# A change to a kernel

A Trainium2 kernel in raw Bass. Each change is traced through the code before it is run; then its result is given, and at the end why.

## The inputs

From the reference program:

~~~python
D_MODEL = 1024
BATCH = 1
SEQ = 128
DEPTH = 1
DEC_BATCH = 1
DEC_SEQ = 512
PAST_LEN = 256
GRID_W = 64
CONV_WIDTH = 512
CONV_K = 3
NA_HEADS = 8
NA_HEAD_DIM = 64
NA_WIDTH = NA_HEADS * NA_HEAD_DIM
WIN_H = 8
WIN_W = 16
COL_BLOCK = 16
COL_BAND = 32
PEER_HEADS = 8
PEER_KEY_DIM = 256
N_KEYS = 128
N_EXPERTS = N_KEYS * N_KEYS
PEER_TOPK = 16
PEER_BLOCK = 128
LN_EPS = 1e-5
NEG_INF = -1e30
ALPHA = (2 * DEPTH) ** 0.25
BETA = (8 * DEPTH) ** -0.25
IN_COLS = 3 * CONV_WIDTH + 3 * NA_WIDTH + 2 * D_MODEL
IN_SPLITS = (CONV_WIDTH, 2 * CONV_WIDTH, 3 * CONV_WIDTH,
             3 * CONV_WIDTH + NA_WIDTH, 3 * CONV_WIDTH + 2 * NA_WIDTH,
             3 * CONV_WIDTH + 3 * NA_WIDTH, 3 * CONV_WIDTH + 3 * NA_WIDTH + D_MODEL)
kernel_name = "hybrid_flow_shortconv_natten_peer_step"
_drawn_inputs = setup_inputs
def setup_inputs(seed: int = 0) -> dict:
    key = jax.random.key(seed)
    ks = jax.random.split(key, 24)
    def nrm(k, shape, s):
        return jax.random.normal(k, shape, jnp.float32) * s
    cache_shape = (DEC_BATCH, DEPTH, PAST_LEN, NA_HEADS, NA_HEAD_DIM)
    return {
        'x_prompt': nrm(ks[0], (BATCH, SEQ, D_MODEL), 1.0),
        'x_sample': nrm(ks[1], (DEC_BATCH, DEC_SEQ, D_MODEL), 1.0),
        'cache_k': nrm(ks[2], cache_shape, 1.0),
        'cache_v': nrm(ks[3], cache_shape, 1.0),
        'c': nrm(ks[4], (DEC_BATCH, D_MODEL), 1.0),
        'c_ctx': nrm(ks[5], (D_MODEL,), 1.0),
        'w_ada': nrm(ks[6], (DEPTH, D_MODEL, 6 * D_MODEL), 0.5 * D_MODEL ** -0.5),
        'b_ada': nrm(ks[7], (DEPTH, 6 * D_MODEL), 0.02),
        'w_in': nrm(ks[8], (DEPTH, D_MODEL, IN_COLS), D_MODEL ** -0.5),
        'conv_w': nrm(ks[9], (DEPTH, CONV_K, CONV_WIDTH), CONV_K ** -0.5),
        'w_conv_out': nrm(ks[10], (DEPTH, CONV_WIDTH, D_MODEL), CONV_WIDTH ** -0.5),
        'w_na_out': nrm(ks[11], (DEPTH, NA_WIDTH, D_MODEL), NA_WIDTH ** -0.5),
        'rpb': nrm(ks[12], (DEPTH, NA_HEADS, 2 * WIN_H - 1, 2 * WIN_W - 1), 0.1),
        'w_o': nrm(ks[13], (DEPTH, D_MODEL, D_MODEL), BETA * D_MODEL ** -0.5),
        'ln1_g': 1.0 + nrm(ks[14], (DEPTH, D_MODEL), 0.02),
        'ln1_b': nrm(ks[15], (DEPTH, D_MODEL), 0.02),
        'w_query': nrm(ks[16], (DEPTH, D_MODEL, PEER_HEADS * PEER_KEY_DIM), D_MODEL ** -0.5),
        'sub_keys': nrm(ks[17], (DEPTH, PEER_HEADS, 2, N_KEYS, PEER_KEY_DIM // 2), (PEER_KEY_DIM // 2) ** -0.5),
        'expert_u': nrm(ks[18], (DEPTH, N_EXPERTS, D_MODEL), D_MODEL ** -0.5),
        'expert_v': nrm(ks[19], (DEPTH, N_EXPERTS, D_MODEL), BETA),
        'ln2_g': 1.0 + nrm(ks[20], (DEPTH, D_MODEL), 0.02),
        'ln2_b': nrm(ks[21], (DEPTH, D_MODEL), 0.02),
    }
def setup_inputs(seed=0):
    import zlib
    import numpy as np
    out = dict(_drawn_inputs(seed))
    spreads = {}
    factors = {'cache_k': 7.762, 'cache_v': 6.773, 'rpb': 64.0, 'ln2_g': 8.702, 'ln2_b': 8.108}
    for name, (base, spread) in spreads.items():
        noise = np.random.default_rng([zlib.crc32(name.encode()), seed]).standard_normal(out[name].shape)
        drawn = base * np.exp(spread * noise) if base else spread * noise
        out[name] = __import__('jax').numpy.asarray(drawn.astype(out[name].dtype))
    for name, factor in factors.items():
        out[name] = (out[name] * factor).astype(out[name].dtype)
    return out
~~~

## The kernel

This version passes the check below. Parts that the changes do not touch are left out, as marked.

~~~python
from contextlib import ExitStack
import numpy as np
import concourse.bass as bass
from concourse import mybir
ALU = mybir.AluOpType
ACT = mybir.ActivationFunctionType
AX = mybir.AxisListType.X
F32 = mybir.dt.float32
U32 = mybir.dt.uint32
P = 128
D = 1024
KD = D // P
CTX, LAT = 128, 512
NT = CTX + LAT
TILES = NT // P
SECTIONS = ((0, CTX), (CTX, LAT))
GRID_W, ROWS = 64, 8
PAST = 256
HEADS, HD = 8, 64
WIN_W, COL_BLOCK, COL_BAND = 16, 16, 32
WIDE = COL_BLOCK + COL_BAND
BLOCKS = GRID_W // COL_BLOCK
RPB_H, RPB_W = 15, 31
PEER_HEADS, TOPK, NKEYS = 8, 16, 128
HK = PEER_HEADS * TOPK
CAND = TOPK * TOPK
GROUP = 8
GROUPS = HK // GROUP
SCALE = HD ** -0.5
ALPHA = 2.0 ** 0.25
EPS = 1e-5
NEG = -1e30
LOWEST = -3.0e38
HALF = 512
MERGE = ("gconv", "gna", "branch")
WSLOTS = 3
SUMMED_LATE = (3, 4)
QUAD = P // 4
LAG = 2
BAND_START = [min(max(j * COL_BLOCK - WIN_W // 2, 0), GRID_W - COL_BAND) for j in range(BLOCKS)]
MASK_OF = [0, 1, 1, 2]
def window_mask():
    m = np.zeros((P, 3, COL_BAND), np.float32)
    for j in (0, 1, 3):
        for p in range(P):
            q = j * COL_BLOCK + p % COL_BLOCK
            start = min(max(q - WIN_W // 2, 0), GRID_W - WIN_W)
            cols = BAND_START[j] + np.arange(COL_BAND)
            m[p, MASK_OF[j], (cols < start) | (cols >= start + WIN_W)] = NEG
    return m.reshape(P, 3 * COL_BAND)
def weight_loads():
    loads = [("ada", g) for g in range(4)]
    for n, g in enumerate(PROJ):
        loads.append(("in", g))
        if n < 4:
            loads += [("ada", 4 + 2 * n), ("ada", 5 + 2 * n)]
    loads.append(("in", 5))
    for s in range(2):
        for hf in range(2):
            loads += [("gconv", s, hf), ("gna", s, hf), ("branch", s, hf)]
        loads += [("out", s, 0), ("out", s, 1)]
        loads += [("query", s, g) for g in range(4)]
    return loads
PROJ = (0, 2, 1, 3, 4)
def mod_adds(g):
    return g + 1 if g < 4 else g + 2
def units():
    out = [("ctx", b, 0, 0) for b in range(2)]
    out += [("lat", hp, j, par) for hp in range(HEADS // 2) for j in range(BLOCKS) for par in range(2)]
    return out
UNITS = units()
NU = len(UNITS)
def exps_upto(n):
    return 4 * (n + 1) if n < 2 else 8 + (n - 1)
def outputs_upto(n):
    return n + 1 if n < 2 else 2 + (n - 1) // 2
def out_block(n):
    return n if n < 2 else 2 + (n - 2) // 2
def backbone(nc, x_prompt, x_sample, xT, ck_T, cache_v, c_T, w_ada, b_ada, w_in, convw_T, w_conv_out,
             w_na_out, rpb_rows, w_o, ln1_g, ln1_b, w_query, sub_keys_T, expert_u, expert_v, ln2_g, ln2_b,
             ident_in, mask_in, iota_in, pickrow_in,
             y_prompt, y_sample, new_k, new_v):
    mods_d = nc.dram_tensor("mods_d", (2, 6 * D), F32, kind="Internal").ap()
    x1_d = nc.dram_tensor("x1_d", (NT, D), F32, kind="Internal").ap()
    u2_d = nc.dram_tensor("u2_d", (NT, D), F32, kind="Internal").ap()
    def rows(prompt, sample, e):
        return prompt[0] if e == 0 else sample[0, (e - 1) * P:e * P, :]
    with ExitStack() as ctx:
        def sem(name):
            return ctx.enter_context(nc.semaphore(name))
        arena = ctx.enter_context(nc.sbuf_tensor("arena", [P, 53184], F32))
        psum = ctx.enter_context(nc.psum_tensor("psum", [P, 8 * HALF], F32))
        def bank(b, n=1):
            return psum[:, b * HALF:(b + n) * HALF]
        def at(off, *shape):
            n = int(np.prod(shape))
            v = arena[:, off:off + n]
            if len(shape) == 2:
                v = v.rearrange("p (a b) -> p a b", b=shape[1])
            if len(shape) == 3:
                v = v.rearrange("p (a b c) -> p a b c", b=shape[1], c=shape[2])
            return v
        W = [at(4096 * i, KD, HALF) for i in range(WSLOTS)] + [at(31744, KD, HALF)]
        UR = [at(12288 + 1024 * i, D) for i in range(GROUP)]
        UT = at(20480, KD, NT)
        Aq, Bk, Cy = at(25600, 4, NT), at(28160, 4, NT), at(30720, 4, NT)
        YNA = [at(33280, 4, CTX), at(33792, 4, LAT)]
        CT = at(33280, 4, NT)
        VB = at(35840, 2 * BLOCKS, HALF)
        MODS = at(35840, 6 * D)[0:2, :]
        CK = at(39936, 4, PAST)
        CV = at(40960, 2, HALF)
        WB = at(41984, HEADS, ROWS, WIDE)
        SK = at(45056, 2 * PEER_HEADS, NKEYS)
        V = at(17408, TILES, HALF)
        KTOK = at(19968, HALF)
        S = [[at(12288 + HALF * i, HALF) for i in range(2)], [at(8192 + HALF * i, HALF) for i in range(3)]]
        PT = [[at(13312 + HALF * i, HALF) for i in range(2)], [at(10240 + HALF * i, HALF) for i in range(2)]]
        PRM = [[at(12288 + 1024 * i, D) for i in range(5)],
               [at(35840 + 1024 * i, D) for i in range(5)]]
        XB = [at(17408, D), at(43008, D)]
        SG = [at(35328, 2, CTX), at(44032, 2, LAT)]
        MT = [at(33792, KD, CTX), at(25600, KD, LAT)]
        QT = [[at(o + 4 * P * i, 4, P) for i in range(2)] for o in (34816, 25600)]
        XR = [at(18432, D)] + [at(40960 + 1024 * (e % 2), D) for e in range(1, TILES)]
        U2 = [at(19456, D)] + [at(29696 + 1024 * (e % 2), D) for e in range(1, TILES)]
        CANDS = [at(12288 if e == 0 else 29696, PEER_HEADS, CAND) for e in range(TILES)]
        EQ = [at(14336 if e == 0 else 40960, PEER_HEADS, CAND) for e in range(TILES)]
        LATE = {e: at(35840 + 2048 * i, 4, HALF) for i, e in enumerate(SUMMED_LATE)}
        VR = [UR] + [[at(1024 * i, D) for i in range(GROUP)]] * (TILES - 1)
# ... lines 131 to 133 left out
        YR = [at(33792 + 1024 * i, D) for i in range(2)]
        small = [47104]
        def keep(*shape):
            v = at(small[0], *shape)
            small[0] += int(np.prod(shape))
            return v
        VAL = [keep(2 * PEER_HEADS * TOPK)] + [at(27648 + 256 * i, 2 * PEER_HEADS * TOPK) for i in range(TILES - 1)]
        IDXS = [keep(2 * PEER_HEADS * TOPK).bitcast(U32)] + [at(28672 + 256 * i, 2 * PEER_HEADS * TOPK).bitcast(U32)
                                                             for i in range(TILES - 1)]
        SW = keep(4, NKEYS)
        IDN, ZERO, PICKROW = keep(P), keep(HALF), keep(QUAD, QUAD)
        IDXF = keep(2 * PEER_HEADS * TOPK)
        EID, EIDF = [keep(HK).bitcast(U32) for _ in range(2)], [keep(HK) for _ in range(2)]
        EIDT = [keep(P).bitcast(U32) for _ in range(2)]
        WT = [keep(P) for _ in range(2)]
        GATE, WTOK, DOTS = [keep(HK) for _ in range(2)], keep(HK), [keep(HK) for _ in range(2)]
        WCOL = [keep(4, QUAD), keep(4, QUAD)]
        DOT, NUM = keep(GROUP), [keep(GROUP).bitcast(U32) for _ in range(2)]
        MODT, CONVW, MASK, IOTA = keep(16, 2), keep(4, 3), keep(3, COL_BAND), keep(TOPK)
        CT2, SIL = keep(KD, 2), keep(KD, 2)
        NMAX, RSUM, RINV = keep(3, 4), keep(3, 4), keep(3, 4)
        STAT, MV, RSTD = keep(12), keep(2), keep(2)
        SMAX, TOPS, GSUM = keep(HK), keep(PEER_HEADS, TOPK), keep(PEER_HEADS)
        POS, PA, AF, BF = keep(HK).bitcast(U32), keep(HK).bitcast(U32), keep(HK), keep(HK)
        assert small[0] <= 53184, small[0]
        w_land = [sem(f"w_land{i}") for i in range(WSLOTS + 1)]
        part_land = [[sem(f"{kind}_land{c}") for c in range(4)] for kind in MERGE]
        consts_in, x_in, bias_in, ctx_in = sem("consts_in"), sem("x_in"), sem("bias_in"), sem("ctx_in")
        bada_in, keys_in = sem("bada_in"), sem("keys_in")
        silu_step, ada_done, mod_added, modt_done, modt_ready = (
            sem("silu_step"), sem("ada_done"), sem("mod_added"), sem("modt_done"), sem("modt_ready"))
        u_ready, mods_out = sem("u_ready"), sem("mods_out")
        proj_done, proj_out, conv_step = sem("proj_done"), sem("proj_out"), sem("conv_step")
# ... lines 167 to 190 left out
        loads = weight_loads()
        slot_of, before, last, counts, landed = {}, {}, {}, [0] * (WSLOTS + 1), {}
        for n, key in enumerate(loads):
# ... lines 194 to 201 left out
        def freed_by(key):
            kind = key[0]
            if kind == "ada":
                return ada_done, key[1] + 1
            if kind == "in":
                return proj_done, 4 * (PROJ.index(key[1]) + 1) if key[1] != 5 else 20 + TILES
            if kind in MERGE:
                return merge_done if kind == "branch" else gates_done, 8 * key[1] + 4 * key[2] + 4
            if kind == "out":
                return wo_done, 1 if key[1] == 0 else TILES
            return q_done, key[2] + 1
        def weights(pe, key):
            pe.wait_ge(w_land[slot_of[key]], landed[key])
            return W[slot_of[key]]
        def merge_weights(pe, kind, s, hf, c):
            if hf == 0:
                return weights(pe, (kind, s, 0))
            pe.wait_ge(part_land[MERGE.index(kind)][c], (32 if kind == "branch" else 16) * (s + 1))
            return W[slot_of[kind, s, 1]]
        def s_buf(n):
            return S[0][n] if n < 2 else S[1][n % 3]
        def pt_buf(n):
            return PT[0][n] if n < 2 else PT[1][n % 2]
        def w_cols(w, c0, n=HALF):
            return w[:, c0:c0 + n].rearrange("(k p) n -> p k n", p=P)
        def all_stored(eng):
            for i in range(2):
                eng.wait_ge(store_out[i], 32 * len(range(i, TILES, 2)))
# ... lines 230 to 232 left out
            def load_u2(e):
                if e >= 3:
                    sp.wait_ge(u_free, HK * (e - 1) + GROUP)
                sp.dma_start(U2B[e], u2_d[e * P:(e + 1) * P, :]).then_inc(u2_in[e % 2], 16)
# ... lines 237 to 276 left out
            def load_x1(e):
                if e >= 2:
                    sp.wait_ge(fin_step, FIN * (e - 1))
                sp.dma_start(X1B[e % 2], x1_d[e * P:(e + 1) * P, :]).then_inc(x1_in[e % 2], 16)
            def second_gate(s):
                sp.dma_start(PRM2[0], mods_d[s:s + 1, 5 * D:6 * D].partition_broadcast(P)).then_inc(prm2_in, 16)
            def store_y(e):
                sp.wait_ge(fin_step, FIN * (e + 1))
                sp.dma_start(rows(y_prompt, y_sample, e), YR[e % 2]).then_inc(y_out[e % 2], 16)
# ... lines 286 to 305 left out
            sp.wait_ge(cache_out, 32)
        @block.gpsimd
        def _(pool):
            pool.dma_start(CT2, c_T).then_inc(consts_in, 16)
            pool.dma_start(IDN, ident_in).then_inc(consts_in, 16)
            pool.dma_start(MODS, b_ada[0:1, :].partition_broadcast(2)).then_inc(bada_in, 16)
            for k in range(KD):
                pool.dma_start(UT[:, k, :], xT[k * P:(k + 1) * P, :]).then_inc(x_in, 16)
            pool.dma_start(CONVW, convw_T).then_inc(consts_in, 16)
            pool.dma_start(MASK, mask_in.rearrange("p (a b) -> p a b", b=COL_BAND)).then_inc(consts_in, 16)
            pool.dma_start(IOTA, iota_in).then_inc(consts_in, 16)
            pool.dma_start(SK, sub_keys_T).then_inc(keys_in, 16)
            pool.dma_start(PICKROW, pickrow_in.partition_broadcast(P)).then_inc(pick_in, 16)
            length = rpb_rows.shape[1]
            for r in range(ROWS):
                for h in range(HEADS):
                    src = bass.AP(rpb_rows.tensor, h * RPB_H * RPB_W + (ROWS - 1 - r) * RPB_W,
                                  [[length, COL_BLOCK], [RPB_W, ROWS], [1, WIDE]])
                    pool.dma_start(WB[r * COL_BLOCK:(r + 1) * COL_BLOCK, h], src).then_inc(bias_in, 16)
            pool.wait_ge(mod_added, 14)
            pool.dma_start(mods_d, MODS).then_inc(mods_out, 16)
            pool.wait_ge(mods_out, 16)
            for t in range(2):
                pool.dma_start(CV[:, t, :], cache_v[0, 0, t * P:(t + 1) * P].rearrange("t h d -> t (h d)")
                               ).then_inc(ctx_in, 16)
            for c in range(4):
                pool.dma_start(CK[:, c, :], ck_T[c * P:(c + 1) * P, :]).then_inc(ctx_in, 16)
            pool.wait_ge(proj_out, 20 + TILES)
            for j in range(BLOCKS):
                for i in range(ROWS):
                    p0 = (i % 2) * GRID_W + BAND_START[j]
# ... lines 337 to 340 left out
            pool.dma_start(new_k[0, 0].rearrange("t h d -> t (h d)"), KTOK).then_inc(cache_out, 16)
            def fetch(side, table, b0, source, slots):
                own = slice(b0, b0 + 4)
                pool.tensor_copy(NUM[side][:, own], source).then_inc(num_ready, 1)
                pool.wait_ge(num_ready, 1)
                pool.sem_clear(num_ready)
                for b in range(b0, b0 + 4):
                    land = (u_land, v_land)[side][b]
                    pool.indirect_dma_start(slots[b], None, table[0], bass.IndirectOffsetOnAxis(
                        ap=NUM[side][:, b:b + 1], axis=0)).then_inc(land, 16)
            def stretch(n, u=None, v=None):
                with pool.Fori(0, n) as g:
                    for b0 in (0, 4):
                        if u:
                            e, g0 = u
                            pool.wait_ge(u_free, GROUP * g + (HK * e + GROUP * g0 + b0 + 4))
                            fetch(0, expert_u, b0, EID[e % 2][:, bass.ds(GROUP * g + (GROUP * g0 + b0), 4)], UR)
                        if v:
# ... lines 359 to 366 left out
            def routed(e):
                pool.wait_ge(pick_step, PICKS * (e + 1))
# ... lines 369 to 390 left out
        def _(pe):
            def ada(g):
                w = weights(pe, ("ada", g))
                if g >= 2:
                    pe.wait_ge(mod_added, mod_adds(g - 2))
                for k in range(KD):
                    mm = pe.matmul(bank(6 + g % 2)[0:2, :], SIL[:, k, :], w[:, k, :], start=k == 0, stop=k == KD - 1)
                mm.then_inc(ada_done, 1)
            def project(n):
                w = weights(pe, ("in", PROJ[n]))
                for c in range(4):
                    i = 4 * n + c
                    if i >= 2:
                        pe.wait_ge(proj_out, i - 1)
                    for k in range(KD):
                        for hf in range(2):
                            mm = pe.matmul(bank(2 * (i % 2) + hf)[:, 0:NT // 2], w[:, k, c * P:(c + 1) * P],
                                           UT[:, k, hf * (NT // 2):(hf + 1) * (NT // 2)],
                                           start=k == 0, stop=k == KD - 1)
                    mm.then_inc(proj_done, 1)
            pe.wait_ge(silu_step, 2)
            for g in range(4):
                ada(g)
            pe.wait_ge(mod_added, 5)
            pe.wait_ge(consts_in, 80)
            for m in range(16):
                mm = pe.transpose(bank(5)[:, 2 * m:2 * m + 2], MODS[:, m * P:(m + 1) * P], IDN[0:2, 0:2])
            mm.then_inc(modt_done, 1)
            pe.wait_ge(u_ready, 16)
            for n in range(5):
                project(n)
                if n < 4:
                    ada(4 + 2 * n)
                    ada(5 + 2 * n)
            w = weights(pe, ("in", 5))
            for t in range(TILES):
                pe.wait_ge(proj_out, 20 + t - 1)
                for k in range(KD):
                    mm = pe.matmul(bank(2 * (t % 2)), UT[:, k, t * P:(t + 1) * P], w[:, k, :], start=k == 0,
                                   stop=k == KD - 1)
                mm.then_inc(proj_done, 1)
            for c in range(4):
                mm = pe.transpose(bank(4)[:, c * P:(c + 1) * P], Bk[:, c, 0:CTX], IDN)
            mm.then_inc(kt_done, 1)
            def scores(n):
                kind, a, j, par = UNITS[n]
                out = bank(n % 2)
                if n == 0:
                    pe.wait_ge(proj_out, 20 + TILES)
                if n >= 2:
                    pe.wait_ge(s_scaled, n - 1)
                if n >= 4:
# ... lines 443 to 457 left out
            def turn(n):
                pe.wait_ge(norm_done, exps_upto(n))
                if n >= 2:
                    pe.wait_ge(pt_out, n - 1)
                for i in range(4):
                    mm = pe.transpose(bank(2 + n % 2)[:, i * P:(i + 1) * P], s_buf(n)[:, i * P:(i + 1) * P], IDN)
                mm.then_inc(pt_done, 1)
# ... lines 465 to 488 left out
            def attention(lo, hi):
                for n in range(lo, hi + 3):
                    if n < hi:
                        scores(n)
                    if lo + 2 <= n < hi + 2:
                        turn(n - 2)
                    if n >= lo + 3:
                        mix(n - 3)
                pe.wait_ge(po_out, outputs_upto(hi - 1))
            def rank_banks(e):
                return (4, 5) if e == 0 else (2, 3)
            def sum_banks(e):
                return bank(6 - 2 * (e % 2), 2)
            def rank_numbers(e):
                pe.wait_ge(pick_step, PICKS * (e + 1))
                if e >= 1:
                    pe.wait_ge(rank_out, 2 * e)
                pe.transpose(bank(rank_banks(e)[0])[:, 0:P], EIDF[e % 2], IDN).then_inc(rank_done, 1)
            def rank_weights(e):
                pe.wait_ge(weighed, e + 1)
                pe.transpose(bank(rank_banks(e)[1])[:, 0:P], WTOK, IDN).then_inc(rank_done, 1)
            def open_sums(e):
                y = sum_banks(e)
                if e >= 2:
                    pe.wait_ge(fin_step, FIN * (e - 2) + 1)
                for hf in range(2):
                    mm = pe.matmul(y[:, hf * HALF:(hf + 1) * HALF], ZERO[:, 0:P], ZERO, start=True, stop=False)
                if e == 0:
                    mm.then_inc(v_free, GROUP)
# ... lines 518 to 530 left out
            def close_sums(e):
                y = sum_banks(e)
                for hf in range(2):
                    mm = pe.matmul(y[:, hf * HALF:(hf + 1) * HALF], ZERO[:, 0:P], ZERO, start=False, stop=True)
                mm.then_inc(y_done, 1)
# ... lines 536 to 539 left out
                def context_sums(n):
                    sum_groups(0, summed[0], summed[0] + n)
                    summed[0] += n
# ... lines 543 to 571 left out
                def turn_u2(e):
                    pe.wait_ge(ln_step, LNS * (e + 1))
                    if e >= 1:
                        pe.wait_ge(ut_out, e)
                    for k in range(KD):
                        mm = pe.transpose(bank(4, 2)[:, k * P:(k + 1) * P],
                                          U2[e][:, k * P:(k + 1) * P], IDN)
                    mm.then_inc(ut_done, 1)
# ... lines 580 to 596 left out
                def key_scores(i):
                    pe.wait_ge(q_out, i + 1)
                    if i >= 2:
                        if (i - 2) // 4 in SUMMED_LATE:
                            pe.wait_ge(ss_out, i - 1 - 4 * SUMMED_LATE[0])
                        else:
                            pe.wait_ge(topk_step, 20 * (i - 1))
                    for c in range(4):
                        mm = pe.matmul(bank(2 + i % 2)[:, c * P:(c + 1) * P], QT[s][i % 2][:, c, :],
                                       SK[:, 4 * (i % 4) + c, :], start=True, stop=True)
                    mm.then_inc(ss_done, 1)
# ... lines 608 to 641 left out
                close_sums(e)
        @block.scalar
        def _(act):
            act.wait_ge(consts_in, 80)
            act.activation(SIL, CT2, ACT.Sigmoid).then_inc(silu_step, 1)
            for i in range(20 + TILES):
                act.wait_ge(proj_done, i + 1)
                b0 = 2 * (i % 2)
                if i < 20:
                    n, c = divmod(i, 4)
                    if i == 12:
                        act.wait_ge(conv_step, 22)
                    dst = (Aq, Bk, Cy, Aq, Bk)[n][:, c, :].rearrange("p (a b) -> p a b", a=2)
                    src = bank(b0, 2).rearrange("p (a b) -> p a b", a=2)[:, :, 0:NT // 2]
                else:
                    b0 = 2 * ((i - 20) % 2)
                    dst, src = V[:, i - 20, :], bank(b0)
                if i // 4 == 3:
                    act.activation(dst[:, 0, 0:CTX], src[:, 0, 0:CTX], ACT.Copy)
                    lat = Aq[:, i % 4, CTX:NT].rearrange("p (j r c) -> p r j c", j=BLOCKS, r=ROWS)
                    early = (NT // 2 - CTX) // GRID_W
                    act.activation(lat[:, 0:early], src[:, 0, CTX:].rearrange("p (r j c) -> p r j c", j=BLOCKS, c=COL_BLOCK),
                                   ACT.Copy)
                    dst = lat[:, early:ROWS]
                    src = src[:, 1, :].rearrange("p (r j c) -> p r j c", j=BLOCKS, c=COL_BLOCK)
                act.activation(dst, src, ACT.Copy).then_inc(proj_out, 1)
            act.wait_ge(kt_done, 1)
            act.activation(KTOK, bank(4), ACT.Copy).then_inc(kt_out, 1)
            def scale(n):
                act.wait_ge(sc_done, n + 1)
                if n >= 3:
                    act.wait_ge(pt_done, n - 2)
                if UNITS[n][0] == "ctx":
                    dst, src = s_buf(n), bank(n % 2)
                else:
                    dst, src = s_buf(n)[:, PAST:HALF], bank(6 + n % 2)[:, 0:PAST]
                act.activation(dst, src, ACT.Copy, scale=SCALE).then_inc(s_scaled, 1)
            def exponents(n):
                act.wait_ge(max_done, n + 1)
                parts = 4 if UNITS[n][0] == "ctx" else 1
                for i in range(parts):
                    v = s_buf(n)[:, i * (HALF // parts):(i + 1) * (HALF // parts)]
                    act.activation(v, v, ACT.Exp, bias=NMAX[:, n % 3, i:i + 1], accum_out=RSUM[:, n % 3, i:i + 1]
                                   ).then_inc(exp_done, 1)
            def take_turned(n):
                act.wait_ge(pt_done, n + 1)
                if n >= 2:
                    act.wait_ge(pv_done, n - 1)
                act.activation(pt_buf(n), bank(2 + n % 2), ACT.Copy).then_inc(pt_out, 1)
            def take_out(n):
                kind, a, j, par = UNITS[n]
# ... lines 693 to 704 left out
            def gate_exponents(e):
                act.wait_ge(pick_step, PICKS * e + SUB_AT)
                act.activation(SMAX, SMAX, ACT.Exp).then_inc(gexp_done, 1)
            def attention(lo, hi):
                for n in range(lo, hi + 3):
                    if n < hi:
                        scale(n)
                    if lo < n <= hi:
                        exponents(n - 1)
                    if lo + 2 <= n <= hi + 1:
                        take_turned(n - 2)
                    if n >= lo + 3:
                        take_out(n - 3)
                    if n == 9:
                        gate_exponents(0)
            def weigh(e):
                act.wait_ge(dots_out, GROUPS * (e + 1))
                if e >= 1:
                    act.wait_ge(rank_done, 2 * e)
                act.activation(WTOK, DOTS[e % 2], ACT.Gelu).then_inc(gelu_done, 1)
            def take_rank(e, n):
                dst, b = ((EIDT, WT)[n][e % 2], (4 if e == 0 else 2) + n)
                act.wait_ge(rank_done, 2 * e + n + 1)
                if e >= 2:
                    act.wait_ge(v_free, HK * (e - 1) + GROUP)
                act.activation(dst.rearrange("p (i j) -> p j i", j=4),
                               bank(b)[:, 0:P].rearrange("p (j i) -> p j i", j=4), ACT.Copy).then_inc(rank_out, 1)
            def load_x(e):
                act.dma_start(XB[min(e, 1)], rows(x_prompt, x_sample, e)).then_inc(xb_in, 16)
# ... lines 734 to 770 left out
                def keep_scores(i):
                    if i // 4 in SUMMED_LATE:
                        act.wait_ge(ss_done, i + 1)
                        act.activation(LATE[i // 4][:, i % 4, :], bank(2 + i % 2), ACT.Copy).then_inc(ss_out, 1)
# ... lines 775 to 784 left out
            def deviation(e):
                act.wait_ge(fin_step, FIN * e + 6)
                act.activation(RSTD[:, 0:1], MV[:, 1:2], ACT.Sqrt).then_inc(fsqrt_done, 1)
# ... lines 788 to 803 left out
        def _(dve):
            def layer_norm(step, base, out, gain, shift, sqrt_sem, sqrt_count):
# ... lines 806 to 809 left out
                dve.wait_ge(step, base + 3)
                dve.tensor_scalar(MV[:, 1:2], MV[:, 1:2], EPS, None, ALU.add).then_inc(step, 1)
                dve.wait_ge(sqrt_sem, sqrt_count)
                dve.reciprocal(RSTD[:, 1:2], RSTD[:, 0:1]).then_inc(step, 1)
                dve.wait_ge(step, base + 5)
                dve.tensor_scalar(out, out, MV[:, 0:1], RSTD[:, 1:2], ALU.subtract, ALU.mult).then_inc(step, 1)
                dve.wait_ge(step, base + 6)
                dve.tensor_tensor(out, out, gain, ALU.mult).then_inc(step, 1)
                dve.wait_ge(step, base + 7)
                dve.tensor_tensor(out, out, shift, ALU.add).then_inc(step, 1)
            dve.memset(ZERO, 0.0).then_inc(zero_set, 1)
            dve.wait_ge(silu_step, 1)
            dve.tensor_tensor(SIL, SIL, CT2, ALU.mult).then_inc(silu_step, 1)
            dve.wait_ge(bada_in, 16)
            def add_mods(g):
                dve.wait_ge(ada_done, g + 1)
                own = MODS[:, g * HALF:(g + 1) * HALF]
                dve.tensor_tensor(own, own, bank(6 + g % 2)[0:2, :], ALU.add).then_inc(mod_added, 1)
            for g in range(4):
                add_mods(g)
            dve.wait_ge(mod_added, 4)
            dve.tensor_scalar(MODS[:, D:2 * D], MODS[:, D:2 * D], 1.0, None, ALU.add).then_inc(mod_added, 1)
            dve.wait_ge(modt_done, 1)
            dve.tensor_copy(MODT, bank(5)[:, 0:32].rearrange("p (a b) -> p a b", b=2)).then_inc(modt_ready, 1)
            dve.wait_ge(modt_ready, 1)
            dve.wait_ge(x_in, 16 * KD)
            for k in range(KD):
                for s, (t0, n_tok) in enumerate(SECTIONS):
                    v = UT[:, k, t0:t0 + n_tok]
                    dve.tensor_scalar(v, v, MODT[:, KD + k, s:s + 1], MODT[:, k, s:s + 1], ALU.mult, ALU.add
                                      ).then_inc(u_ready, 1)
            for g in range(4, 10):
                add_mods(g)
            dve.wait_ge(proj_out, 12)
            dve.wait_ge(consts_in, 80)
            dve.tensor_tensor(Aq, Aq, Bk, ALU.mult).then_inc(conv_step, 1)
            dve.wait_ge(conv_step, 1)
            for c in range(4):
                dve.tensor_scalar(CT[:, c, :], Aq[:, c, :], CONVW[:, c, 1:2], None, ALU.mult).then_inc(conv_step, 1)
            dve.wait_ge(conv_step, 5)
            for c in range(4):
# ... lines 851 to 859 left out
                                             ).then_inc(conv_step, 1)
            dve.wait_ge(conv_step, 21)
            dve.tensor_tensor(Cy, Cy, CT, ALU.mult).then_inc(conv_step, 1)
            for g in range(10, 12):
                add_mods(g)
            dve.wait_ge(mod_added, 13)
            dve.tensor_scalar(MODS[:, 4 * D:5 * D], MODS[:, 4 * D:5 * D], 1.0, None, ALU.add).then_inc(mod_added, 1)
            def window(n):
                kind, a, j, par = UNITS[n]
                if kind == "lat":
                    if n == 2:
                        dve.wait_ge(bias_in, 16 * ROWS * HEADS)
                    dve.wait_ge(sc_done, n + 1)
                    if n >= 3:
# ... lines 874 to 877 left out
                    dve.scalar_tensor_tensor(v, bank(n % 2)[:, 0:PAST].rearrange("p (r c) -> p r c", c=COL_BAND), SCALE,
                                             WB[:, h, :, off:off + COL_BAND], ALU.mult, ALU.add).then_inc(win_step, 1)
                    dve.wait_ge(win_step, 2 * (n - 2) + 1)
                    mask = MASK[:, MASK_OF[j]:MASK_OF[j] + 1, :].to_broadcast([P, ROWS, COL_BAND])
                    dve.tensor_tensor(v, v, mask, ALU.add).then_inc(win_step, 1)
                    dve.wait_ge(win_step, 2 * (n - 1))
                dve.wait_ge(s_scaled, n + 1)
                parts = 4 if kind == "ctx" else 1
                dve.tensor_reduce(NMAX[:, n % 3, 0:parts], s_buf(n).rearrange("p (a b) -> p a b", a=parts), AX, ALU.max,
                                  negate=True).then_inc(max_done, 1)
            def normalise(n):
                parts = 4 if UNITS[n][0] == "ctx" else 1
                dve.wait_ge(exp_done, exps_upto(n))
                dve.reciprocal(RINV[:, n % 3, 0:parts], RSUM[:, n % 3, 0:parts]).then_inc(recip_done, 1)
                dve.wait_ge(recip_done, n + 1)
                for i in range(parts):
                    v = s_buf(n)[:, i * (HALF // parts):(i + 1) * (HALF // parts)]
                    dve.tensor_scalar(v, v, RINV[:, n % 3, i:i + 1], None, ALU.mult).then_inc(norm_done, 1)
            def dot_products(e, g, b0, n):
                for b in range(b0, b0 + n):
                    dve.wait_ge(u_land[b], 16 * GROUPS * e + 16 * g + 16)
                    dve.tensor_tensor_reduce(UR[b], UR[b], U2B[e], 1.0, 0.0, ALU.mult, ALU.add,
                                             DOT[:, b:b + 1]).then_inc(u_free, 1)
            def keep_dots(e, g):
                dve.wait_ge(u_free, GROUP * g + (HK * e + 2 * GROUP))
                dve.tensor_copy(DOTS[e % 2][:, bass.ds(GROUP * g, GROUP)], DOT).then_inc(dots_out, 1)
                dve.wait_ge(dots_out, GROUPS * e + g + 1)
# ... lines 905 to 929 left out
                def done(ins):
                    step[0] += 1
                    ins.then_inc(pick_step, 1)
                def settle():
                    dve.wait_ge(pick_step, step[0])
# ... lines 935 to 940 left out
                def best(lo):
                    for h in range(PEER_HEADS):
                        done(dve.max(TOPS[:, h, lo:lo + 8], CANDS[e][:, h, :]))
                def places(lo):
                    for h in range(PEER_HEADS):
                        done(dve.max_index(pos[:, h, lo:lo + 8], TOPS[:, h, lo:lo + 8], CANDS[e][:, h, :]))
                def key_numbers(side):
                    digit = digits[side].rearrange("p (h k) -> p h k", k=TOPK)
                    done(dve.tensor_tensor(eq, digit.unsqueeze(3).to_broadcast(cube), iota, ALU.is_equal))
                    settle()
                    done(dve.tensor_tensor(eq, eq, idxf[:, :, side, :].unsqueeze(2).to_broadcast(cube), ALU.mult))
                    settle()
                    done(dve.tensor_reduce(digit, eq, AX, ALU.add))
# ... lines 954 to 1036 left out
                def best(c, lo):
                    o = (4 * qg + c) * TOPK + lo
                    return slice(o, o + 8)
# ... lines 1040 to 1065 left out
            def groups(e, lo, hi):
                if lo == hi:
                    return
                with dve.Fori(lo, hi) as g:
                    dot_products(e, g, 0, GROUP)
                    keep_dots(e, g)
            def weigh(e):
                dve.wait_ge(gelu_done, e + 1)
                dve.tensor_tensor(WTOK, WTOK, GATE[e % 2], ALU.mult).then_inc(weighed, 1)
            def choose(e):
                for qg in range(4):
                    rank_keys(e, qg)
                for part in range(PARTS):
                    route(e, part)
# ... lines 1080 to 1111 left out
FINISHED_IN = {1: (), 2: (0,), 3: (1,), 4: (2,), 5: (3, 4)}
LNS = 12
FIN = 10
SUB_AT = 2 + 5 * PEER_HEADS + 1
ROUTE_AT = (0, 2 + PEER_HEADS, 2 + 3 * PEER_HEADS, SUB_AT, SUB_AT + 7, SUB_AT + 10, SUB_AT + 15)
PARTS = len(ROUTE_AT) - 1
PICKS = ROUTE_AT[-1]
CTX_GROUPS = (5, 7, 9, 11, 13, 15, 16, 16, 16)
LAT_DOTS = 14
_OUTS = [((1, CTX, D), "y_prompt"), ((1, LAT, D), "y_sample"), ((1, 1, CTX, HEADS, HD), "new_k"),
         ((1, 1, CTX, HEADS, HD), "new_v")]
def kernel(**inputs):
# ... lines 1124 to 1130 left out
    laid = {
# ... lines 1132 to 1138 left out
        "w_o": i["w_o"], "ln1_g": i["ln1_g"], "ln1_b": i["ln1_b"], "w_query": i["w_query"],
        "sub_keys_T": i["sub_keys"][0].reshape(2 * PEER_HEADS, NKEYS, P).transpose(2, 0, 1),
        "expert_u": i["expert_u"], "expert_v": i["expert_v"], "ln2_g": i["ln2_g"], "ln2_b": i["ln2_b"],
        "ident_in": _np.eye(P, dtype=_np.float32), "mask_in": window_mask(),
        "iota_in": _np.tile(_np.arange(TOPK, dtype=_np.float32), (P, 1)),
        "pickrow_in": _np.eye(QUAD, dtype=_np.float32).reshape(1, QUAD, QUAD),
    }
    nc = _bacc.Bacc("TRN2", target_bir_lowering=False, num_devices=1)
    arrays, args = {}, []
    for name, a in laid.items():
        a = _np.ascontiguousarray(a)
        arrays[f"in_{name}_dram"] = a
        args.append(nc.dram_tensor(f"in_{name}_dram", a.shape, _mybir.dt.from_np(a.dtype), kind="ExternalInput").ap())
    for shape, name in _OUTS:
        args.append(nc.dram_tensor(f"out_{name}_dram", shape, F32, kind="ExternalOutput").ap())
# ... lines 1154 to 1157 left out
~~~

## The check

Each version is built for the chip and then run in the instruction-level simulator with its race detector on. The run must end, and the outputs must be finite and agree with the reference within bounds. A version can fail by a data race, a semaphore race, a deadlock, NaN or inf, wrong values, a read of memory that it has not written, or a refusal by the build. The simulator fills memory that was never written with NaN and refuses most reads of bytes that still belong to an earlier tile. The race detector takes semaphore waits and drains, with what follows from them, as order. Queue order serves between TensorE's matmuls and transposes, except in the row-tile case below; on another engine it does not order a compute instruction's write after an earlier compute instruction's read, whatever the distance. It also counts as data races, when nothing orders them, two engines on one PSUM bank and 32-partition quadrant, reads included; two matmuls from different row tiles of one tiling mode into one bank and quadrant; and two Pool instructions in which different Q7 cores both read or both write the same 16 partitions, the cores being counted from each operand's start partition. A wait on an engine's compute instruction covers its earlier compute instructions. Most reads of SBUF or PSUM bytes last written under another tensor's name are refused, padding included.

## Change 1, to the kernel above

~~~diff
--- before.py
+++ after.py
@@ -54,14 +54,15 @@
         loads.append(("in", g))
         if n < 4:
             loads += [("ada", 4 + 2 * n), ("ada", 5 + 2 * n)]
-    loads.append(("in", 5))
     for s in range(2):
         for hf in range(2):
             loads += [("gconv", s, hf), ("gna", s, hf), ("branch", s, hf)]
         loads += [("out", s, 0), ("out", s, 1)]
         loads += [("query", s, g) for g in range(4)]
     return loads
-PROJ = (0, 2, 1, 3, 4)
+PROJ = (0, 2, 1, 5, 3, 4)
+PROJ_AT = (0, 4, 8, 12, 12 + TILES, 16 + TILES, 20 + TILES)
+PROJ_ALL = PROJ_AT[-1]
 def mod_adds(g):
     return g + 1 if g < 4 else g + 2
 def units():
@@ -78,7 +79,7 @@
     return n if n < 2 else 2 + (n - 2) // 2
 def backbone(nc, x_prompt, x_sample, xT, ck_T, cache_v, c_T, w_ada, b_ada, w_in, convw_T, w_conv_out,
              w_na_out, rpb_rows, w_o, ln1_g, ln1_b, w_query, sub_keys_T, expert_u, expert_v, ln2_g, ln2_b,
-             ident_in, mask_in, iota_in, pickrow_in,
+             ident_in, sel_in, mask_in, iota_in, pickrow_in,
              y_prompt, y_sample, new_k, new_v):
     mods_d = nc.dram_tensor("mods_d", (2, 6 * D), F32, kind="Internal").ap()
     x1_d = nc.dram_tensor("x1_d", (NT, D), F32, kind="Internal").ap()
@@ -108,6 +109,8 @@
         CT = at(33280, 4, NT)
         VB = at(35840, 2 * BLOCKS, HALF)
         MODS = at(35840, 6 * D)[0:2, :]
+        SILP = at(12288, KD, QUAD)
+        PARTS4 = [at(12544 + HALF * i, HALF) for i in range(2)]
         CK = at(39936, 4, PAST)
         CV = at(40960, 2, HALF)
         WB = at(41984, HEADS, ROWS, WIDE)
@@ -150,7 +153,7 @@
         WCOL = [keep(4, QUAD), keep(4, QUAD)]
         DOT, NUM = keep(GROUP), [keep(GROUP).bitcast(U32) for _ in range(2)]
         MODT, CONVW, MASK, IOTA = keep(16, 2), keep(4, 3), keep(3, COL_BAND), keep(TOPK)
-        CT2, SIL = keep(KD, 2), keep(KD, 2)
+        CT2, SIL, SEL = keep(KD, 2), keep(KD, 2), keep(2)
         NMAX, RSUM, RINV = keep(3, 4), keep(3, 4), keep(3, 4)
         STAT, MV, RSTD = keep(12), keep(2), keep(2)
         SMAX, TOPS, GSUM = keep(HK), keep(PEER_HEADS, TOPK), keep(PEER_HEADS)
@@ -160,6 +163,7 @@
         part_land = [[sem(f"{kind}_land{c}") for c in range(4)] for kind in MERGE]
         consts_in, x_in, bias_in, ctx_in = sem("consts_in"), sem("x_in"), sem("bias_in"), sem("ctx_in")
         bada_in, keys_in = sem("bada_in"), sem("keys_in")
+        cond_in, ada_out, ada_summed = sem("cond_in"), sem("ada_out"), sem("ada_summed")
         silu_step, ada_done, mod_added, modt_done, modt_ready = (
             sem("silu_step"), sem("ada_done"), sem("mod_added"), sem("modt_done"), sem("modt_ready"))
         u_ready, mods_out = sem("u_ready"), sem("mods_out")
@@ -204,7 +208,7 @@
             if kind == "ada":
                 return ada_done, key[1] + 1
             if kind == "in":
-                return proj_done, 4 * (PROJ.index(key[1]) + 1) if key[1] != 5 else 20 + TILES
+                return proj_done, PROJ_AT[PROJ.index(key[1]) + 1]
             if kind in MERGE:
                 return merge_done if kind == "branch" else gates_done, 8 * key[1] + 4 * key[2] + 4
             if kind == "out":
@@ -306,8 +310,6 @@
             sp.wait_ge(cache_out, 32)
         @block.gpsimd
         def _(pool):
-            pool.dma_start(CT2, c_T).then_inc(consts_in, 16)
-            pool.dma_start(IDN, ident_in).then_inc(consts_in, 16)
             pool.dma_start(MODS, b_ada[0:1, :].partition_broadcast(2)).then_inc(bada_in, 16)
             for k in range(KD):
                 pool.dma_start(UT[:, k, :], xT[k * P:(k + 1) * P, :]).then_inc(x_in, 16)
@@ -330,7 +332,7 @@
                                ).then_inc(ctx_in, 16)
             for c in range(4):
                 pool.dma_start(CK[:, c, :], ck_T[c * P:(c + 1) * P, :]).then_inc(ctx_in, 16)
-            pool.wait_ge(proj_out, 20 + TILES)
+            pool.wait_ge(proj_out, PROJ_AT[4])
             for j in range(BLOCKS):
                 for i in range(ROWS):
                     p0 = (i % 2) * GRID_W + BAND_START[j]
@@ -392,43 +394,64 @@
             def ada(g):
                 w = weights(pe, ("ada", g))
                 if g >= 2:
+                    pe.wait_ge(ada_out, g - 1)
+                for k in range(KD):
+                    j = k % 4
+                    mm = pe.matmul(bank(6 + g % 2)[QUAD * j:QUAD * (j + 1), :], SILP[:, k, :], w[:, k, :],
+                                   start=k < 4, stop=k >= 4, tile_position=(0, QUAD * j))
+                mm.then_inc(ada_done, 1)
+            def ada_sum(g):
+                pe.wait_ge(ada_out, g + 1)
+                if g >= 2:
                     pe.wait_ge(mod_added, mod_adds(g - 2))
-                for k in range(KD):
-                    mm = pe.matmul(bank(6 + g % 2)[0:2, :], SIL[:, k, :], w[:, k, :], start=k == 0, stop=k == KD - 1)
-                mm.then_inc(ada_done, 1)
+                pe.matmul(bank(4 + g % 2)[0:2, :], SEL, PARTS4[g % 2], start=True, stop=True).then_inc(ada_summed, 1)
             def project(n):
                 w = weights(pe, ("in", PROJ[n]))
                 for c in range(4):
-                    i = 4 * n + c
+                    i = PROJ_AT[n] + c
                     if i >= 2:
                         pe.wait_ge(proj_out, i - 1)
                     for k in range(KD):
+                        if i == 0:
+                            pe.wait_ge(u_ready, 2 * (k + 1))
                         for hf in range(2):
                             mm = pe.matmul(bank(2 * (i % 2) + hf)[:, 0:NT // 2], w[:, k, c * P:(c + 1) * P],
                                            UT[:, k, hf * (NT // 2):(hf + 1) * (NT // 2)],
                                            start=k == 0, stop=k == KD - 1)
                     mm.then_inc(proj_done, 1)
-            pe.wait_ge(silu_step, 2)
-            for g in range(4):
+            def project_values():
+                w = weights(pe, ("in", 5))
+                for t in range(TILES):
+                    i = PROJ_AT[3] + t
+                    pe.wait_ge(proj_out, i - 1)
+                    for k in range(KD):
+                        mm = pe.matmul(bank(2 * (i % 2)), UT[:, k, t * P:(t + 1) * P], w[:, k, :], start=k == 0,
+                                       stop=k == KD - 1)
+                    mm.then_inc(proj_done, 1)
+            pe.wait_ge(silu_step, 3)
+            pe.wait_ge(cond_in, 48)
+            ada(0)
+            for g in range(1, 4):
                 ada(g)
+                ada_sum(g - 1)
+            ada_sum(3)
             pe.wait_ge(mod_added, 5)
-            pe.wait_ge(consts_in, 80)
             for m in range(16):
                 mm = pe.transpose(bank(5)[:, 2 * m:2 * m + 2], MODS[:, m * P:(m + 1) * P], IDN[0:2, 0:2])
             mm.then_inc(modt_done, 1)
-            pe.wait_ge(u_ready, 16)
-            for n in range(5):
-                project(n)
+            for n in range(6):
+                if PROJ[n] == 5:
+                    project_values()
+                else:
+                    project(n)
+                if 1 <= n <= 4:
+                    ada_sum(2 + 2 * n)
+                    ada_sum(3 + 2 * n)
                 if n < 4:
                     ada(4 + 2 * n)
                     ada(5 + 2 * n)
-            w = weights(pe, ("in", 5))
-            for t in range(TILES):
-                pe.wait_ge(proj_out, 20 + t - 1)
-                for k in range(KD):
-                    mm = pe.matmul(bank(2 * (t % 2)), UT[:, k, t * P:(t + 1) * P], w[:, k, :], start=k == 0,
-                                   stop=k == KD - 1)
-                mm.then_inc(proj_done, 1)
+            pe.wait_ge(proj_out, PROJ_ALL)
+            pe.wait_ge(mod_added, mod_adds(11))
             for c in range(4):
                 mm = pe.transpose(bank(4)[:, c * P:(c + 1) * P], Bk[:, c, 0:CTX], IDN)
             mm.then_inc(kt_done, 1)
@@ -436,7 +459,7 @@
                 kind, a, j, par = UNITS[n]
                 out = bank(n % 2)
                 if n == 0:
-                    pe.wait_ge(proj_out, 20 + TILES)
+                    pe.wait_ge(proj_out, PROJ_ALL)
                 if n >= 2:
                     pe.wait_ge(s_scaled, n - 1)
                 if n >= 4:
@@ -642,28 +665,40 @@
                 close_sums(e)
         @block.scalar
         def _(act):
-            act.wait_ge(consts_in, 80)
+            for dst, src in ((CT2, c_T), (SEL, sel_in), (IDN, ident_in)):
+                act.dma_start(dst, src).then_inc(cond_in, 16)
+            act.wait_ge(cond_in, 48)
             act.activation(SIL, CT2, ACT.Sigmoid).then_inc(silu_step, 1)
-            for i in range(20 + TILES):
+            def take_partial(g):
+                act.wait_ge(ada_done, g + 1)
+                if g >= 2:
+                    act.wait_ge(ada_summed, g - 1)
+                act.activation(PARTS4[g % 2], bank(6 + g % 2), ACT.Copy).then_inc(ada_out, 1)
+            for g in range(4):
+                take_partial(g)
+            for i in range(PROJ_ALL):
+                if i in PROJ_AT[1:5]:
+                    g = 2 + 2 * PROJ_AT.index(i)
+                    take_partial(g)
+                    take_partial(g + 1)
                 act.wait_ge(proj_done, i + 1)
                 b0 = 2 * (i % 2)
-                if i < 20:
-                    n, c = divmod(i, 4)
-                    if i == 12:
+                if PROJ_AT[3] <= i < PROJ_AT[4]:
+                    dst, src = V[:, i - PROJ_AT[3], :], bank(b0)
+                else:
+                    n, c = divmod(i if i < PROJ_AT[3] else i - TILES, 4)
+                    if i == PROJ_AT[4]:
                         act.wait_ge(conv_step, 22)
                     dst = (Aq, Bk, Cy, Aq, Bk)[n][:, c, :].rearrange("p (a b) -> p a b", a=2)
                     src = bank(b0, 2).rearrange("p (a b) -> p a b", a=2)[:, :, 0:NT // 2]
-                else:
-                    b0 = 2 * ((i - 20) % 2)
-                    dst, src = V[:, i - 20, :], bank(b0)
-                if i // 4 == 3:
-                    act.activation(dst[:, 0, 0:CTX], src[:, 0, 0:CTX], ACT.Copy)
-                    lat = Aq[:, i % 4, CTX:NT].rearrange("p (j r c) -> p r j c", j=BLOCKS, r=ROWS)
-                    early = (NT // 2 - CTX) // GRID_W
-                    act.activation(lat[:, 0:early], src[:, 0, CTX:].rearrange("p (r j c) -> p r j c", j=BLOCKS, c=COL_BLOCK),
-                                   ACT.Copy)
-                    dst = lat[:, early:ROWS]
-                    src = src[:, 1, :].rearrange("p (r j c) -> p r j c", j=BLOCKS, c=COL_BLOCK)
+                    if n == 3:
+                        act.activation(dst[:, 0, 0:CTX], src[:, 0, 0:CTX], ACT.Copy)
+                        lat = Aq[:, c, CTX:NT].rearrange("p (j r c) -> p r j c", j=BLOCKS, r=ROWS)
+                        early = (NT // 2 - CTX) // GRID_W
+                        act.activation(lat[:, 0:early],
+                                       src[:, 0, CTX:].rearrange("p (r j c) -> p r j c", j=BLOCKS, c=COL_BLOCK), ACT.Copy)
+                        dst = lat[:, early:ROWS]
+                        src = src[:, 1, :].rearrange("p (r j c) -> p r j c", j=BLOCKS, c=COL_BLOCK)
                 act.activation(dst, src, ACT.Copy).then_inc(proj_out, 1)
             act.wait_ge(kt_done, 1)
             act.activation(KTOK, bank(4), ACT.Copy).then_inc(kt_out, 1)
@@ -818,13 +853,14 @@
                 dve.wait_ge(step, base + 7)
                 dve.tensor_tensor(out, out, shift, ALU.add).then_inc(step, 1)
             dve.memset(ZERO, 0.0).then_inc(zero_set, 1)
-            dve.wait_ge(silu_step, 1)
-            dve.tensor_tensor(SIL, SIL, CT2, ALU.mult).then_inc(silu_step, 1)
+            dve.memset(SILP, 0.0).then_inc(silu_step, 1)
+            dve.wait_ge(silu_step, 2)
+            dve.tensor_tensor(SILP[:, :, 0:2], SIL, CT2, ALU.mult).then_inc(silu_step, 1)
             dve.wait_ge(bada_in, 16)
             def add_mods(g):
-                dve.wait_ge(ada_done, g + 1)
+                dve.wait_ge(ada_summed, g + 1)
                 own = MODS[:, g * HALF:(g + 1) * HALF]
-                dve.tensor_tensor(own, own, bank(6 + g % 2)[0:2, :], ALU.add).then_inc(mod_added, 1)
+                dve.tensor_tensor(own, own, bank(4 + g % 2)[0:2, :], ALU.add).then_inc(mod_added, 1)
             for g in range(4):
                 add_mods(g)
             dve.wait_ge(mod_added, 4)
@@ -838,10 +874,10 @@
                     v = UT[:, k, t0:t0 + n_tok]
                     dve.tensor_scalar(v, v, MODT[:, KD + k, s:s + 1], MODT[:, k, s:s + 1], ALU.mult, ALU.add
                                       ).then_inc(u_ready, 1)
-            for g in range(4, 10):
+            for g in range(4, 8):
                 add_mods(g)
             dve.wait_ge(proj_out, 12)
-            dve.wait_ge(consts_in, 80)
+            dve.wait_ge(consts_in, 48)
             dve.tensor_tensor(Aq, Aq, Bk, ALU.mult).then_inc(conv_step, 1)
             dve.wait_ge(conv_step, 1)
             for c in range(4):
@@ -860,7 +896,7 @@
                                              ).then_inc(conv_step, 1)
             dve.wait_ge(conv_step, 21)
             dve.tensor_tensor(Cy, Cy, CT, ALU.mult).then_inc(conv_step, 1)
-            for g in range(10, 12):
+            for g in range(8, 12):
                 add_mods(g)
             dve.wait_ge(mod_added, 13)
             dve.tensor_scalar(MODS[:, 4 * D:5 * D], MODS[:, 4 * D:5 * D], 1.0, None, ALU.add).then_inc(mod_added, 1)
@@ -1139,7 +1175,8 @@
         "w_o": i["w_o"], "ln1_g": i["ln1_g"], "ln1_b": i["ln1_b"], "w_query": i["w_query"],
         "sub_keys_T": i["sub_keys"][0].reshape(2 * PEER_HEADS, NKEYS, P).transpose(2, 0, 1),
         "expert_u": i["expert_u"], "expert_v": i["expert_v"], "ln2_g": i["ln2_g"], "ln2_b": i["ln2_b"],
-        "ident_in": _np.eye(P, dtype=_np.float32), "mask_in": window_mask(),
+        "ident_in": _np.eye(P, dtype=_np.float32),
+        "sel_in": _np.tile(_np.eye(QUAD, 2, dtype=_np.float32), (4, 1)), "mask_in": window_mask(),
         "iota_in": _np.tile(_np.arange(TOPK, dtype=_np.float32), (P, 1)),
         "pickrow_in": _np.eye(QUAD, dtype=_np.float32).reshape(1, QUAD, QUAD),
     }
~~~

### Trace

1. The diff, in order.
- `weight_loads`, `PROJ`, `PROJ_AT`, `PROJ_ALL`: the value projection moves to position 3; PROJ_AT = (0,4,8,12,17,21,25).
- `SILP` at 12288 (8x32 = 256 floats, to 12544), `PARTS4` at 12544 and 13056 (to 13568), `SEL` kept, 2 more floats.
- Semaphores `cond_in`, `ada_out`, `ada_summed`; `freed_by` for "in".
- Pool: CT2 and IDN loads leave; the wait before VB copies becomes PROJ_AT[4] = 17.
- PE: `ada` in four column tiles on banks 6/7, `ada_sum` into banks 4/5, `project`, `project_values`, new waits.
- ACT: loads CT2, SEL, IDN; `take_partial`; reordered evacuation.
- DVE: SILP memset and product, `add_mods` from banks 4/5, regrouping, `consts_in` 48.
- Host: `sel_in` after `ident_in`.

2. Constants. `consts_in` had CT2, IDN, CONVW, MASK, IOTA = 80; three remain, 48. DVE waits 48; the PE and ACT waits of 80 are gone. Printed code has no other 80. IDN is now covered by `cond_in` 48 on PE. CT2 for DVE: `silu_step` 2 includes ACT's Sigmoid, which followed `cond_in` 48. Closed.

3. `silu_step`: memset +1 (DVE) and Sigmoid +1 (ACT) both meet; the wait is 2, the full sum, so both are required. The product makes 3; PE waits 3. Is any wait met by differing increments? A wait for 1 no longer exists. Closed.

4. `ada` operands. SILP[:, k, :] is [128, 32] stationary; output partitions 32j..32j+32 of bank 6+g%2; tile_position (0, 32j) matches the output start. Contraction is 128 rows, so all tiles share one row tile; column tiles on differing quadrants of one bank are allowed. For k<4 start is set on each quadrant; the zero region is bank x written quadrant, so the four starts do not clear each other. k=4..7 add with stop. Is the last matmul's increment enough for tiles j=0..2? The Trainium skill's tensor page states matmuls complete in program order. Tile size is not printed as an argument; output width 32 and K 128 give it. Closed.

5. SILP columns 2..31 are zero by memset, so partial rows 32j+2.. are zero, finite. SEL: tile of eye(32,2) four times, [128,2]; SEL.T @ PARTS4 sums rows 32j+r for r=0,1 into rows 0,1. fp32 throughout. Right.

6. Space at 12288..13568. W slots 0..2 cover 0..12288 and slot 3 starts at 31744. UR, S[0], PT[0], PRM[0] use 12288 up. S[0][0] first written by ACT `scale(0)` after `sc_done`, and PE `scores(0)` waits proj_out 25. Last PARTS4 reader is PE ada_sum(11), before that on PE, and PE waits mod_added mod_adds(11)=13 before kt transposes. ACT's `scale(0)` waits `sc_done` >= 1, so PE ada_sum(11) is done. Then is SILP's last reader, ada(11), also earlier on PE: yes. PRM[0] and UR loads by ACT and Pool: UR fetches follow routing. PRM[0] loads sit in left-out ACT lines; PRM[0] shares 12288 with S[0], which attention uses, so those must wait for something after attention unit 1. Closed. Slot 3 at 31744..35840 overlaps Cy (30720..33280), CT (33280..35840), and remains unchanged by printed lines; its users are in left-out lines.

7. Weight slots. `loads` order: ada0-3, in0, ada4, ada5, in2, ada6, ada7, in1, ada8, ada9, in5, ada10, ada11, in3, in4. PROJ loop with n<4 emits ada pairs after n=0..3, and PE uses: project(0), ada4,5; project(1), sums, ada6,7; project(2), ada8,9; values, ada10,11; project(4), project(5). Order agrees. `freed_by("in",5)` = PROJ_AT[4]=17, ("in",4)=25, ("in",3)=21. ada: ada_done g+1. Good.
The slot allocation lines are left out. Could it place weights in slot 3 by position or index? That cannot be read; printed keys keep their kind.

8. Banks 0..3 in projections: i = PROJ_AT[n]+c. Wait proj_out i-1 means evacuation of i-2 done. Value tile i=12..16 uses bank 2*(i%2), ACT b0=2*(i%2). i=17 (bank pair 2,3) waits 16, meaning items 0..15. Correct. proj_out is written only by ACT, in order. For n=3 in ACT, i=17: divmod(13... with i-5=12 gives n=3,c=0. i=21 gives n=4. PROJ_AT[4]=17 wait conv_step 22. Good. The ACT multi-evacuation split for n==3 matches.

9. ACT take_partial order: `i in PROJ_AT[1:5]` = 4, 8, 12, 17. index(4)=1 gives g=4,5; 8 gives 6,7; 12 gives 8,9; 17 gives 10,11. PE order: project(0) items 0..3, ada4, ada5, project(1) items 4..7. ada(4) waits ada_out 3, fine; ada(5) waits 4. ACT takes 4 after item 3, waiting ada_done 5. take_partial(4) waits ada_summed 3: PE's ada_sum(0..3) came earlier. take_partial(6): waits ada_summed 5, i.e. sum 4. PE: n=1: project(1), ada_sum(4), ada_sum(5), ada(6). Sums follow item 7. Project(1) item 4 waits proj_out 3, item 6 waits 5: ACT gives item 4 after take_partial(4,5), whose ada are done before project(1). No cycle.
ada(6) waits ada_out 5: done. Last: ada_sum(10),(11) after project(4) at n=4 (2+8=10). ACT took 10,11 before item 17, needing ada_summed 9,10 (sums 8,9, issued at n=3 after values). Sound.

10. ada_sum waits mod_adds(g-2): ada_sum(10) waits mod_adds(8)=10. DVE adds 4..7 before conv, 8..11 after conv_step 22. DVE conv needs proj_out 12 only: all by item 11. ada_sum(8) at n=3 waits mod_adds(6)=8, made by add_mods(6) before conv. ada_sum(9) waits mod_adds(7)=9. add_mods(7) waits ada_summed 8 (sum 7 at n=2, after project(2)). ada_sum(10) waits 10: add_mods(8) after conv; project(4), item 17's evacuation waits conv 22, which only needs items 0..11. DVE is not waiting on PE there. Conv's CT write region 33280..35840 against slot 3 is as before in kind, though timing moved: who guards slot 3's reuse is left out.

11. V at 17408..19968 is written at items 12..16, now before conv rather than after. XB[0] at 17408 is later; UR overlaps 12288..20480 later. KTOK 19968. Aq etc. disjoint. VB at 35840..44032 overlaps MODS (35840..41984). Pool's VB copies wait proj_out 17, but Pool earlier waited mod_added 14 and mods_out 16, so MODS is stored. Does PE's or DVE's MODS access remain? The transposes of MODS ended before modt_done. mod_added 14 comes after all adds. CV, CK writes likewise. VB reads V: proj_out 17 covers V. Closed.

12. Bank 5 and MODT: transposes into bank 5 wait mod_added 5, covering add_mods(3), bank 5's reader. DVE copies bank 5 to MODT after modt_done. Next writer of bank 5: ada_sum(5), waits mod_added mod_adds(3)=4; that does not cover the MODT copy. Yet project(0) waits `u_ready`, made after the copy on DVE; a wait covers earlier instructions. Closed. Bank 4 for kt: waits mod_adds(11)=13; mod_adds(11)=g+2=13: adds 0..11 is 12 plus one =13. Could the 13 be met by another? The second +1 waits 13. Good. Bank 4's KTOK read by ACT follows.

13. project u_ready: `i == 0` waits 2(k+1); DVE writes two per k in order. Item 1 follows k=7's wait. Good. MODS DVE adds at ada_summed, versus bada_in 16. PARTS4 whole-bank read covers all four written quadrants. ACT read bank 6 vs PE ada(g+2): waits ada_out g+1: for g+2, `ada_out, g-1` form matches. ada_sum reads PARTS4 after ada_out g+1; ACT rewrites after ada_summed. Banks 6/7 later used by attention `bank(6+n%2)`: DVE writes after sc_done, so after ACT's item 24, since scores wait 25. Good.

14. Arena limit: 2 more floats (8 bytes); keeps start at 47104. Sum: VAL 256, IDXS 256, SW 512, IDN 128, ZERO 512, PICKROW 1024, IDXF 256, EID 256, EIDF 256, EIDT 256, WT 256, GATE 256, WTOK 128, DOTS 256, WCOL 256, DOT/NUM 24, MODT 32, CONVW 12, MASK 96, IOTA 16, CT2/SIL/SEL 34, NMAX.. 36, STAT 16, SMAX 128, TOPS 128, GSUM 8, POS..BF 512 = 5906 floats, or 53010 of 53184: 212040 bytes of 212736. Fits.

15. `sel_in` sits second after ident_in in both argument order and dict. Its shape [128,2] matches. ACT as HWDGE issuer is legal.

16. No fault found. Riskiest is bank 5 and the sums' handshake, closed by `pe.wait_ge(u_ready, 2 * (k + 1))` and `mod_adds`. The residue is the left-out slot allocation and its region at slot 3. The forecast is a pass.

Verdict before the run: it passes the check (chance of passing: 80 in 100).

### Result

The version passed the check.

## Why change 1 passed

A near version failed with a data race:

~~~text
PsumBankConflict: PSUM bank conflict (core 0): PE WRITE(psum) and the earlier DVE READ(psum) both use PSUM bank 4, partitions 0-31, and nothing orders them: the earlier instruction is DVE instruction #54 and engine PE is only synchronized with DVE instructions through #53.
Prior Instruction I-5578 : DVE TensorTensor wait:S[ada_summed]>=11 out=[dt.float32@arena_set+40960:[[53184, 2], [1, 512]]] in=[dt.float32@arena_set+40960:[[53184, 2], [1, 512]], dt.float32@psum_set+2048:[[4096, 2], [1, 512]]] op=AluOpType.add  update:S[mod_added]++1
[cut]
~~~

From that version to this one:

~~~diff
--- before.py
+++ after.py
@@ -452,4 +452,5 @@
                     ada(5 + 2 * n)
             pe.wait_ge(proj_out, PROJ_ALL)
+            pe.wait_ge(mod_added, mod_adds(11))
             for c in range(4):
                 mm = pe.transpose(bank(4)[:, c * P:(c + 1) * P], Bk[:, c, 0:CTX], IDN)
~~~

The change moves the last mods reads onto the bank of the key transposes. `add_mods(g)` now reads `bank(4 + g % 2)[0:2, :]`, so `add_mods(10)` reads bank 4, which the transposes into `bank(4)[:, c * P:(c + 1) * P]` overwrite. In the original kernel `add_mods` read `bank(6 + g % 2)`, so those two never met.

The near version has `pe.wait_ge(proj_out, PROJ_ALL)` but not the next line. Value 25 covers ACT's evacuations, not the DVE reads after `conv_step` 22. PE's latest wait on the adds is in `ada_sum(11)`: `mod_adds(9)` = 11. The message names the pair: the DVE instruction waits `S[ada_summed]>=11`, which is `add_mods(10)`, output at 40960 = 35840 + 10 x 512, input at bank 4. PE is synchronised only through #53, likely `add_mods(9)`.

The added `pe.wait_ge(mod_added, mod_adds(11))` asks for 13. Twelve adds and the first scale increment make 13, and the second scale waits for 13 itself, so only finished adds, `add_mods(10)` and `add_mods(11)` included, can meet it. The rule is from the message and the check; the Trainium skill likewise says TensorE writes and VectorE reads on one bank and quadrant must not coincide.

On a chip. No chip run of this version is shown, and a pass in the simulator leaves that open.

The trace in hindsight. The forecast was right. Step 12 decided it: it took bank 4 for the key transposes, counted `mod_adds(11)` as 13, and showed that the second scale cannot supply it. The near run confirms that this line is needed.

Step 11 has two false statements. "VB at 35840..44032": 8 x 512 = 4096 floats, so it ends at 39936. "now before conv rather than after": conv waits `proj_out` 12 and the value copies do not wait for conv, so the two are unordered.

Step 13 also errs where it says of banks 6 and 7 in attention that "DVE writes after sc_done". The printed use is ACT's read of `bank(6 + n % 2)[:, 0:PAST]` in `scale(n)`, and no printed DVE line writes those banks.

Steps 6 and 7 left slot 3's reuse to left-out lines, and step 6 also inferred PRM[0]'s timing. The pass settles both doubts for the simulator.

To carry over. When a reduction's result moves to another PSUM bank, list that bank's next writer and check that its wait covers the last read by every other engine; here a wait on ACT's counter did not cover the DVE read.
